# Two-layer trunk mixing differential attention, latent attention, state-space heads and gated FFN

A Trainium2 kernel in Tile, and a series of changes to it. Each change is traced through the code, then its result is given.

An opening phase interprets the string `START` letter by letter: it loads and transposes `x`, sums squares for the first norm, computes four modulation chunks into `mod[0]` and builds blocks of the relative-position bias in DRAM as `bias_d`. Each of the two layers then runs `mix` (state-space groups, latent attention, differential attention), an output product and the `Ffn` class. Most products hold operands as high and low `F32R` tiles and accumulate in PSUM banks taken from two pools, `ps_m` and `ps_a`. Dependencies follow the order in which the code reads and writes each tile; a tag with `bufs` slots makes a new tile wait until an earlier one has been released by its readers.

## The inputs

The reference program's inputs, by name, type and shape:

~~~text
x: float32 [1, 512, 1024]
c: float32 [1, 1024]
positions: int32 [1, 512]
rel_bias: float32 [32, 4]
ada_w: float32 [2, 1024, 6144]
ada_b: float32 [2, 6144]
norm_mix: float32 [2, 1024]
norm_ffn: float32 [2, 1024]
w_in: float32 [2, 1024, 8112]
da_q_norm: float32 [2, 64]
da_k_norm: float32 [2, 64]
da_lambda: float32 [2, 4, 64]
da_subln: float32 [2, 128]
mla_q_a_norm: float32 [2, 256]
mla_kv_a_norm: float32 [2, 128]
mla_w_uq: float32 [2, 256, 768]
mla_w_ukv: float32 [2, 128, 1024]
mla_q_norm: float32 [2, 96]
mla_k_norm: float32 [2, 96]
ssm_conv_w: float32 [2, 4, 2048]
ssm_conv_b: float32 [2, 2048]
ssm_dt_bias: float32 [2, 16]
ssm_a_log: float32 [2, 16]
ssm_d: float32 [2, 16]
ssm_norm: float32 [2, 1024]
w_branch_a: float32 [2, 512, 1024]
w_branch_b: float32 [2, 512, 1024]
w_branch_c: float32 [2, 1024, 1024]
w_out: float32 [2, 1024, 1024]
ffn_w_up: float32 [2, 1024, 5632]
ffn_conv_w: float32 [2, 3, 5632]
ffn_conv_b: float32 [2, 5632]
ffn_w_down: float32 [2, 2816, 1024]
~~~

## The kernel

This version passes the check below. Parts that the changes do not touch are left out, as marked.

~~~python
import math
from contextlib import ExitStack
import concourse.bass as bass
import concourse.tile as tile
from concourse import mybir
from concourse.masks import make_identity
from concourse._compat import with_exitstack
F32 = mybir.dt.float32
F32R = mybir.dt.float32r
I32 = mybir.dt.int32
AF = mybir.ActivationFunctionType
ALU = mybir.AluOpType
AX = mybir.AxisListType
PSUM = bass.MemoryType.PSUM
DRAM = bass.MemoryType.DRAM
P = 128
S = 512
T = S // P
D = 1024
KT = D // P
DEPTH = 2
EPS = 1e-6
NEG = -1.0e30
DA_H, DA_D = 4, 64
MLA_H, MLA_QK, NOPE, ROPE, MLA_V = 8, 96, 64, 32, 64
SSM_H, SSM_G, SSM_HD = 16, 4, 64
FFN = 2816
NPAIR = FFN // P
BUCKETS, MAX_DIST = 32, 128
ROPE_THETA = 10000.0
C_QA, C_KA, C_VA, C_CQ, C_CKV, C_Z, C_XBC, C_DT, C_G = 0, 512, 1024, 1536, 1792, 1952, 2976, 5024, 5040
V_NMIX, V_NFFN, V_SCW = 48, 56, 64
V_SCB, V_FCB, V_FCW = 128, 144, 188
V_QA, V_KVA, V_SUB, V_SN, V_DQ, V_DK, V_MQ, V_MK = 320, 322, 323, 324, 332, 333, 334, 335
NVEC = 336
ON_PE = ()
START = "LSSSTGTVNSNNGSNSGSSTTSGTSSGSNGSGTSSGSTT"
HOLD = 2
SEAM = ((2.3, 0.95, 3.2, 1.2), (2.5, 1.05, 2.55, 1.5))
MLA_SHAPE = (1.2, 0.8, 0.95, 1.1)
DA_SHAPE = (1.1, 1.0, 0.95, 1.1)
MLA_HEAD = (5.737, 2.613)
MLA_FILL = (1.36, 1.38, 1.44, 1.76, 2.66)
DA_HEAD = (15.262, 15.3)
DA_FILL = (6.8, 6.12, 6.2, 5.98, 4.8)
BLK = [sum(range(1, t + 1)) * P for t in range(T + 1)]
def bucket_starts():
    half = BUCKETS // 2
    starts = [float(b) for b in range(1, half + 1)]
    for b in range(half + 1, BUCKETS):
        starts.append(float(math.ceil(half * (MAX_DIST / half) ** ((b - half) / half) - 1e-9)))
    return starts
@with_exitstack
def trunk_kernel(ctx: ExitStack, tc: tile.TileContext, a: dict, out: bass.AP):
    nc = tc.nc
    cst = ctx.enter_context(tc.tile_pool(name="cst", bufs=1, reuse_waits="tile"))
    big = ctx.enter_context(tc.tile_pool(name="big", bufs=1, reuse_waits="tile"))
    wp = ctx.enter_context(tc.tile_pool(name="wp", bufs=3, reuse_waits="tile"))
    sm = ctx.enter_context(tc.tile_pool(name="sm", bufs=4, reuse_waits="tile"))
    banks = {}
    bank_scope = ctx.enter_context(ExitStack())
    def use_banks(nm, na):
        bank_scope.close()
        banks["m"] = bank_scope.enter_context(tc.tile_pool(name="ps_m", bufs=nm, space=PSUM, reuse_waits="tile"))
        banks["a"] = bank_scope.enter_context(tc.tile_pool(name="ps_a", bufs=na, space=PSUM, reuse_waits="tile"))
    use_banks(4, 4)
    dram = ctx.enter_context(tc.tile_pool(name="dram", bufs=1, space=DRAM))
    def mbank():
        return banks["m"].tile([P, 512], F32, name="mb")
    def abank():
        return banks["a"].tile([P, 512], F32, name="ab")
    def small(shape, name, bufs=4):
        return sm.tile(shape, F32, name=name, tag=name, bufs=bufs)
    ident = cst.tile([P, P], F32, name="ident")
    make_identity(nc, ident)
    ones = cst.tile([P, P], F32, name="ones")
    nc.vector.memset(ones, 1.0)
    tri = cst.tile([P, P], F32, name="tri")
    nc.gpsimd.affine_select(tri, ones, pattern=[[1, P]], compare_op=ALU.is_ge, fill=0.0, base=0, channel_multiplier=-1)
    nhalf = cst.tile([P, 9], F32, name="nhalf")
    nc.vector.memset(nhalf, -0.5)
    sel = cst.tile([P, SSM_H], F32R, name="sel")
# ... lines 83 to 90 left out
    def load(segs):
        raw = wp.tile([P, 1024], F32, name="wr", bufs=3)
# ... lines 93 to 101 left out
    LINE = 16
    uses = [0]
    def split(raw, n, pool=None, shift=0, own=0):
        if pool is None:
# ... lines 106 to 108 left out
            hi, lo = [wp.tile([P, 1024 + 3 * LINE], F32R, name=nm)[:, LINE * o:LINE * o + n] for nm, o in zip(("wh", "wl"), at)]
        else:
            hi, lo = [pool.tile([P, 1024], F32R, name=nm)[:, own:own + n] for nm in ("wh", "wl")]
# ... lines 112 to 126 left out
    def feat_groups(w, cols, nk, rhs, evac):
        st = {}
        joined = cols[1] == cols[0] + P
        def group(k0):
            n = min(4, nk - k0)
            def prep():
                rows = w[k0 * P:(k0 + n) * P, :].rearrange("(k p) c -> p k c", p=P)
                if joined:
                    raw = load([(0, (n, 256), rows[:, :, cols[0]:cols[0] + 256])])
                    view = "p (k i c) -> p i k c"
                else:
                    raw = load([(i * n * P, (n, P), rows[:, :, c:c + P]) for i, c in enumerate(cols)])
                    view = "p (i k c) -> p i k c"
                wh, wl = split(raw, n * 256)
                bg(2)
                return [x[:, 0:n * 256].rearrange(view, k=n, i=2) for x in (wh, wl)]
            def mm(weights):
                vh, vl = weights
                if k0 == 0:
                    st["banks"] = [mbank(), mbank()]
                for k in range(n):
                    xh, xl = rhs(k0 + k)
                    for i in range(2):
                        mm3(st["banks"][i], vh[:, i, k], vl[:, i, k], xh, xl, k0 + k == 0, k0 + k == nk - 1)
                    if k0 + k == nk - 1:
                        for i in range(2):
                            evac(i, st["banks"][i])
                    yield 1.28
            return prep, mm
        return [group(k0) for k0 in range(0, nk, 4)]
    def tok_groups(w, segs, hh, hl, evac):
        width = sum(n for _, n in segs)
        st = {}
        def group(half):
            def prep():
                rows = w[half * 512:(half + 1) * 512, :].rearrange("(k p) c -> p k c", p=P)
                raw = wp.tile([P, 1024], F32, name="wr", bufs=3)
                rv_, off = raw[:, 0:4 * width].rearrange("p (k c) -> p k c", k=4), 0
                for c, n in segs:
                    nc.sync.dma_start(out=rv_[:, :, off:off + n], in_=rows[:, :, c:c + n])
                    off += n
                return split(raw, 4 * width, shift=1)
            def mm(weights):
                wh, wl = weights
                if half == 0:
                    st["banks"] = [mbank().rearrange("p (t c) -> p t c", t=2) for _ in range(2)]
                for t in range(T):
                    bank = st["banks"][t // 2]
                    o = bank[:, t % 2, 0:width]
                    ts_ = slice(t * P, (t + 1) * P)
                    first, last = half == 0 and t % 2 == 0, half == 1 and t % 2 == 1
                    for k in range(4):
                        kk = 4 * half + k
                        sl = slice(k * width, (k + 1) * width)
                        nc.tensor.matmul(o, hh[:, kk, ts_], wh[:, sl], start=first and k == 0, stop=False)
                        nc.tensor.matmul(o, hh[:, kk, ts_], wl[:, sl], start=False, stop=False)
                        nc.tensor.matmul(o, hl[:, kk, ts_], wh[:, sl], start=False, stop=last and k == 3)
                    if last:
                        evac(t // 2, bank)
                    yield 1.28
            return prep, mm
        return [group(0), group(1)]
    HALF = (slice(0, S // 2), slice(S // 2, S))
    def feat_halves(w, cols, nk, rhs, evac, joint, pool=None, spare=0):
        st = {}
        def prep():
            out = []
            for k0 in range(0, nk, 4):
                n = min(4, nk - k0)
                raw = load([(0, (n, 256), w[k0 * P:(k0 + n) * P, cols[0]:cols[0] + 256].rearrange("(k p) c -> p k c", p=P))])
                out.append([x[:, 0:n * 256].rearrange("p (k i c) -> p i k c", k=n, i=2) for x in split(raw, n * 256, pool if nk - k0 <= 4 * spare else None, 1)])
            return out
        def mm(weights, h):
            if h == 0 or not joint:
                st["banks"] = [mbank(), mbank()]
            for k in range(nk):
                vh, vl = weights[k // 4]
                xh, xl = rhs(k)
                for i in range(2):
                    o = st["banks"][i][:, HALF[h]]
                    mm3(o, vh[:, i, k % 4], vl[:, i, k % 4], xh[:, HALF[h]], xl[:, HALF[h]], k == 0, k == nk - 1)
                if k == nk - 1 and not (joint and h == 0):
                    for i in range(2):
                        if joint:
                            evac(i, st["banks"][i])
                        else:
                            evac(i, st["banks"][i][:, HALF[h]], HALF[h])
                yield 0.64
        return prep, mm
    def run_halves(product):
        prep, mm = product
        weights = prep()
        for h in range(2):
            for _ in mm(weights, h):
                pass
    def latent_product(l, pool, hh, hl):
        width = 432
        def group(g):
            rows = a["w_in"][l][g * 256:(g + 1) * 256, :].rearrange("(k p) c -> p k c", p=P)
            raw = wp.tile([P, 1024], F32, name="wr", bufs=3)
            rv_ = raw[:, 0:2 * width].rearrange("p (k c) -> p k c", k=2)
            nc.sync.dma_start(out=rv_[:, :, 0:416], in_=rows[:, :, C_CQ:C_CQ + 416])
            nc.sync.dma_start(out=rv_[:, :, 416:width], in_=rows[:, :, C_DT:C_DT + 16])
            return split(raw, 2 * width, pool if g == 3 else None, 1, 0 if l else LINE)
        def prep():
            return [group(g) for g in range(3)]
        def mm(weights, h):
            if h == 0:
                weights.append(group(3))
            banks = [mbank(), mbank()]
            for k in range(KT):
                wh, wl = weights[k // 2]
                sl = slice(k % 2 * width, (k % 2 + 1) * width)
                for ti in range(2):
                    ts_ = slice((2 * h + ti) * P, (2 * h + ti + 1) * P)
                    o = banks[ti][:, 0:width]
                    nc.tensor.matmul(o, hh[:, k, ts_], wh[:, sl], start=k == 0, stop=False)
                    nc.tensor.matmul(o, hh[:, k, ts_], wl[:, sl], start=False, stop=False)
                    nc.tensor.matmul(o, hl[:, k, ts_], wh[:, sl], start=False, stop=k == KT - 1)
                if k == KT - 1:
                    if h == 0:
                        cqs.append(latp.tile([P, 2, 256], F32, name="lat0"))
                        cqs.append(latp.tile([P, 2, 256], F32, name="lat1"))
                    for ti in range(2):
                        nc.scalar.activation(cqs[-2 + h][:, ti], banks[ti][:, 0:256], AF.Copy)
                        nc.vector.tensor_copy(out=ckr[:, 2 * h + ti], in_=banks[ti][:, 256:width])
                yield 1.1
        return prep, mm
# ... lines 255 to 260 left out
    def seam(last, norm, first, us):
# ... lines 262 to 289 left out
        hold[0] = HOLD
    def run_groups(groups):
        for prep, mm in groups:
            for _ in mm(prep()):
                pass
    def lin_feat(*args):
        run_groups(feat_groups(*args))
    def lin_tok(*args):
        run_groups(tok_groups(*args))
    vec = [cst.tile([P, NVEC], F32, name=f"vec{l}") for l in range(DEPTH)]
    rowv = [{} for _ in range(DEPTH)]
    def mod_vectors(l, vp):
        r1 = vp.tile([P, P], F32, name="r1")
        def rows(r, src, n):
            nc.sync.dma_start(out=r1[r:r + n, :], in_=src)
# ... lines 305 to 313 left out
    def vectors(l, vp):
        r2 = vp.tile([P, P], F32, name="r2")
        r3 = vp.tile([P, P], F32, name="r3")
        nc.vector.memset(r3, 1.0)
        def rows(t, r, src, n):
            nc.sync.dma_start(out=t[r:r + n, :], in_=src)
        rv = rowv[l]
        for nm, key in (("dtb", "ssm_dt_bias"), ("alog", "ssm_a_log"), ("dvec", "ssm_d")):
            t_ = cst.tile([P, SSM_H], F32, name=nm)
# ... lines 323 to 350 left out
        lp = vp.tile([P, 4, DA_D], F32, name="lp")
        nc.sync.dma_start(out=lp, in_=a["da_lambda"][l:l + 1].rearrange("o a d -> o (a d)").broadcast_to([P, 4 * DA_D]))
        pr = vp.tile([P, 2, DA_D], F32, name="pr")
        lpv = lp.rearrange("p (a b) d -> p a b d", b=2)
        nc.vector.tensor_tensor(out=pr, in0=lpv[:, :, 0], in1=lpv[:, :, 1], op=ALU.mult)
        lsum = vp.tile([P, 2], F32, name="lsum")
        nc.vector.tensor_reduce(out=lsum, in_=pr, axis=AX.X, op=ALU.add)
        nc.scalar.activation(lsum, lsum, AF.Exp)
        lam = cst.tile([P, 1], F32, name="lam")
# ... lines 360 to 362 left out
        for nm, key in (("q", "mla_q_norm"), ("k", "mla_k_norm")):
            w32 = cst.tile([P, ROPE], F32, name=f"w32{nm}")
            nc.sync.dma_start(out=w32, in_=a[key][l:l + 1, NOPE:MLA_QK].broadcast_to([P, ROPE]))
            rv["w" + nm] = w32
    sin = cst.tile([P, T, ROPE // 2], F32, name="sin")
    cos = cst.tile([P, T, ROPE // 2], F32, name="cos")
    def rotary(vp):
        pos_i = vp.tile([P, T], I32, name="pos_i")
        nc.sync.dma_start(out=pos_i, in_=a["positions"].rearrange("o (t p) -> p (o t)", p=P))
        pos_q = vp.tile([P, T], F32, name="pos_q")
        nc.vector.tensor_copy(out=pos_q, in_=pos_i)
        freq = vp.tile([P, ROPE // 2], F32, name="freq")
# ... lines 375 to 377 left out
        ang = vp.tile([P, T, half], F32, name="ang")
        nc.vector.tensor_tensor(out=ang, in0=pos_q.unsqueeze(2).broadcast_to([P, T, half]),
                                in1=freq.unsqueeze(1).broadcast_to([P, T, half]), op=ALU.mult)
        turns = vp.tile([P, T, half], F32, name="turns")
# ... lines 382 to 395 left out
    c_act = cst.tile([P, KT], F32, name="c_act")
    def conditioning(vp):
        c8 = vp.tile([KT, P], F32, name="c8")
        nc.sync.dma_start(out=c8, in_=a["c"].rearrange("o (k p) -> (o k) p", p=P))
        cps = abank()
        nc.tensor.transpose(out=cps[:, 0:KT], in_=c8, identity=ident[0:KT, 0:KT])
        c_half = vp.tile([P, KT], F32, name="c_half")
        nc.vector.tensor_scalar(out=c_half, in0=cps[:, 0:KT], scalar1=0.5, scalar2=None, op0=ALU.mult)
        nc.scalar.activation(c_act, c_half, AF.Tanh)
        nc.vector.scalar_tensor_tensor(out=c_act, in0=c_act, scalar=1.0, in1=c_half, op0=ALU.add, op1=ALU.mult)
# ... lines 406 to 409 left out
    def transpose_x(x_tok, xT):
        for k in range(KT):
            xp = abank()
            for t in range(T):
                nc.tensor.transpose(out=xp[:, t * P:(t + 1) * P], in_=x_tok[:, t, k * P:(k + 1) * P], identity=ident)
            nc.any.tensor_copy(out=xT[:, k], in_=xp)
            yield
    mod = [cst.tile([P, 48], F32, name=f"mod{l}") for l in range(DEPTH)]
    def mod_steps(l, j, pool=None):
        acc = []
        width = 2 if pool else 1
        def step(s):
            if s == 0:
                acc.append(pool.tile([P, 512], F32, name="macc", bufs=3) if pool else sm.tile([P, 512], F32, name="macc", bufs=2))
            src = a["ada_w"][l][s * width * P:(s + 1) * width * P, j * 512:(j + 1) * 512].rearrange("(k p) c -> p k c", p=P)
            if pool:
                raw = pool.tile([P, 1024], F32, name="wm0", bufs=8)
                nc.sync.dma_start(out=raw.rearrange("p (k c) -> p k c", k=2), in_=src)
            else:
                raw = wp.tile([P, 512], F32, name="wg", bufs=2)
                nc.sync.dma_start(out=raw, in_=src[:, 0])
            def pin(ins):
                tc.keep_in_program_order(ins)
            for k in range(width):
                kk = width * s + k
                rk = raw[:, k * 512:(k + 1) * 512]
                if kk == 0:
                    ins = nc.vector.tensor_scalar(out=acc[0], in0=rk, scalar1=c_act[:, 0:1], scalar2=None, op0=ALU.mult)
                else:
                    ins = nc.vector.scalar_tensor_tensor(out=acc[0], in0=rk, scalar=c_act[:, kk:kk + 1], in1=acc[0],
                                                         op0=ALU.mult, op1=ALU.add)
                pin(ins)
        def total():
            mp = mbank()
            for q in range(4):
                ins = nc.tensor.transpose(out=mp[:, q * P:(q + 1) * P], in_=acc[0][:, q * P:(q + 1) * P], identity=ident)
                if pool:
                    tc.keep_in_program_order(ins)
            cs_ = slice(4 * j, 4 * j + 4)
            tot = small([P, 4], "modsum", 2)
            nc.vector.tensor_reduce(out=tot, in_=mp.rearrange("p (q r) -> p q r", q=4), axis=AX.X, op=ALU.add)
# ... lines 451 to 458 left out
    def mod_steps_pe(l, j, pool):
        st = {}
        n = KT // 2
        def step(s):
            if s == 0:
                st["bank"] = mbank()
            raw = pool.tile([P, 1024], F32, name="wm0", bufs=8)
            src = a["ada_w"][l][2 * s * P:2 * (s + 1) * P, j * 512:(j + 1) * 512].rearrange("(k p) c -> p k c", p=P)
            nc.sync.dma_start(out=raw.rearrange("p (k c) -> p k c", k=2), in_=src)
            for k in range(2):
                kk = 2 * s + k
                for q in range(4):
                    tc.keep_in_program_order(nc.tensor.matmul(
                        st["bank"][:, q:q + 1], raw[:, k * 512 + q * P:k * 512 + (q + 1) * P], c_act[:, kk:kk + 1],
                        start=kk == 0 and q == 0, stop=kk == KT - 1 and q == 3))
            if s == n - 1:
                cs_ = slice(4 * j, 4 * j + 4)
                nc.vector.tensor_tensor(out=mod[l][:, cs_], in0=st["bank"][:, 0:4], in1=vec[l][:, cs_], op=ALU.add)
        return [lambda s=s: step(s) for s in range(n)]
    def mod_queue(l, chunks):
        out, late = [], None
# ... lines 480 to 484 left out
    bias_d = dram.tile([P, DA_H, BLK[T]], F32, name="bias_d")
    x_d = dram.tile([P, KT, S], F32, name="x_d")
    QG = P // BUCKETS
    NJ = P // (DA_H * QG)
    early, SLOW, DEEP = [], (4, 6), 1
    BIAS = [(t, g) for t in range(T)[::-1] for g in range(4)]
    SOON = BIAS[:8]
    NC = 2 * QG * DA_H
    ORDER = (7, 1, 3, 5, 0, 2, 4, 6)
    def rel_tables(bp, ip):
        pk_i = ip.tile([P, S], I32, name="pk_i")
        nc.sync.dma_start(out=pk_i, in_=a["positions"].broadcast_to([P, S]))
        tab = ip.tile([P, DA_H], F32, name="tab")
        nc.sync.dma_start(out=tab, in_=a["rel_bias"].unsqueeze(0).broadcast_to([QG, BUCKETS, DA_H]))
        lr = bp.tile([P, 2, 2, 2, QG, DA_H], F32, name="lr")
        nc.vector.memset(lr.rearrange("p k j i q h -> p (k j i q h)"), 0.0)
        diff = ip.tile([P, P], F32, name="diff")
        nc.vector.tensor_tensor(out=diff[:, 1:P], in0=ident[:, 1:P], in1=ident[:, 0:P - 1], op=ALU.subtract)
        nc.vector.tensor_copy(out=diff[:, 0:P:BUCKETS], in_=ident[:, 0:P:BUCKETS])
        hdiff = ip.tile([P, P], F32, name="hdiff")
        nc.vector.tensor_scalar(out=hdiff, in0=diff, scalar1=0.5, scalar2=None, op0=ALU.mult)
        nc.vector.scalar_tensor_tensor(out=hdiff[:, 0:P:BUCKETS], in0=ident[:, BUCKETS - 1:P:BUCKETS], scalar=0.5,
                                       in1=hdiff[:, 0:P:BUCKETS], op0=ALU.mult, op1=ALU.add)
        st_row = ip.tile([1, QG, BUCKETS], F32, name="st_row")
        for b, x in enumerate([-1.0e9] + bucket_starts()):
            nc.vector.memset(st_row[:, :, b:b + 1], x)
        stp = abank()
        nc.tensor.matmul(stp[:, 0:1], st_row.rearrange("o i b -> o (i b)"), ones[0:1, 0:1], start=True, stop=True)
        start = ip.tile([P, 1], F32, name="start")
        nc.vector.tensor_copy(out=start, in_=stp[:, 0:1])
        pk = bp.tile([P, S], F32, name="pk")
        nc.vector.tensor_copy(out=pk, in_=pk_i)
        pq = bp.tile([P, S // QG], F32, name="pq")
        pkv = pk.rearrange("p (g i) -> p i g", i=QG)
        for i in range(QG):
            pr = slice(i * BUCKETS, (i + 1) * BUCKETS)
            nc.vector.tensor_scalar(out=pq[pr], in0=pkv[pr, i], scalar1=start[pr], scalar2=None, op0=ALU.subtract)
        pqh = bp.tile([P, S // QG], F32, name="pqh")
        nc.vector.tensor_scalar(out=pqh, in0=pq, scalar1=0.5, scalar2=None, op0=ALU.add)
        dp = abank()
        nc.tensor.matmul(dp[:, 0:DA_H], hdiff, tab, start=True, stop=True)
        nc.tensor.matmul(dp[:, DA_H:2 * DA_H], diff, tab, start=True, stop=True)
        dv = dp[:, 0:2 * DA_H].rearrange("p (k h) -> p k h", k=2)
        for i in range(QG):
            pr = slice(i * BUCKETS, (i + 1) * BUCKETS)
            for odd in range(2):
                nc.vector.tensor_copy(out=lr[pr, :, odd, odd, i], in_=dv[pr])
        return pk, pq, pqh, lr.rearrange("p k j i q h -> p k j (i q h)")
    def rel_bias(bp, tables, t, g):
        pk, pq, pqh, lr = tables
        nq = NJ * QG
        at = BIAS.index((t, g))
        signs = (0, 1, 2, 3, 5, 7) if at < len(SOON) else (0, 1, 2, 3, 5)
        n = (t + 1) * P
        def step(t, g, j):
            c, w = (t * 4 + g) * NJ + j, t * P + (P if j % 2 else g * nq + (j + 1) * QG)
            if j in SLOW:
                st = bp.tile([P, S], F32, name="sp", bufs=(DEEP + 1) * len(SLOW))
                nc.gpsimd.tensor_scalar(out=st[:, 0:w], in0=pk[:, 0:w], scalar1=pq[:, c:c + 1], scalar2=None, op0=ALU.is_le)
            else:
                st = bp.tile([P, S], F32, name="st", bufs=8)
                if j in signs:
                    nc.scalar.activation(st[:, 0:w], pk[:, 0:w], AF.Sign, bias=pqh[:, c:c + 1], scale=-1.0)
                else:
                    nc.vector.tensor_scalar(out=st[:, 0:w], in0=pk[:, 0:w], scalar1=pq[:, c:c + 1],
                                            scalar2=None, op0=ALU.is_le)
            return st[:, 0:w]
        bank = mbank() if at < len(SOON) else abank()
        while len(early) < min(len(BIAS), at + 1 + DEEP):
            early.append({j: step(*BIAS[len(early)], j) for j in SLOW})
        slow = early[at]
        sts = {j: slow[j] if j in SLOW else step(t, g, j) for j in ORDER}
        for odd in (1, 0):
            for q in range(4):
                j, own = 2 * q + odd, slice(q * NC, (q + 1) * NC)
                nc.tensor.matmul(bank[own, 0:sts[j].shape[1]], lr[:, int(j not in signs), odd], sts[j],
                                 start=odd == 1, stop=odd == 0, tile_position=(0, q * NC))
        ob = bp.tile([P, S], F32, name="ob", bufs=3)
        nc.any.tensor_copy(out=ob[:, 0:n], in_=bank[:, 0:n])
        nc.gpsimd.dma_start(out=bias_d[g * nq:(g + 1) * nq].rearrange("q h n -> (q h) n")[:, BLK[t]:BLK[t + 1]], in_=ob[:, 0:n])
    def norm_r(np_, x_tok):
        ss = small([P, T], "xss", 1)
        for t in range(T):
            sq = np_.tile([P, D], F32, name="sq")
            ins = nc.scalar.activation(sq, x_tok[:, t], AF.Square, accum_out=ss[:, t:t + 1])
            if t == 0:
                tc.keep_in_program_order(ins)
            yield
        r = rstd_of(ss, T, D, "nh")
        rb = abank()
        for t in range(T):
            nc.tensor.matmul(rb[:, t * P:(t + 1) * P], r[:, t:t + 1].broadcast_to([P, P]), ident, start=True, stop=True)
        yield rb
# ... lines 578 to 583 left out
    def norm_tiles(np_, x, l, s1, sh0, rb, hh, hl, sl, ks):
        for k in ks:
            tmp = np_.tile([P, S // 2], F32, name="tmp", bufs=3)
# ... lines 587 to 592 left out
    def h_tiles():
        return big.tile([P, KT, S], F32R, name="hh"), big.tile([P, KT, S], F32R, name="hl")
    def norm_halves(np_, x, l, v_norm, sh0, sc0):
        s1 = norm_scale(l, v_norm, sc0)
        sacc = np_.tile([P, S + 8 * (v_norm == V_NFFN)], F32, name="sacc")
        hh, hl = h_tiles()
        st = {}
        def add(ks, sl):
            for k in ks:
                if k == 0:
                    nc.scalar.activation(sacc[:, sl], x[:, k, sl], AF.Square)
                else:
                    sq = np_.tile([P, S // 2], F32, name="tmp", bufs=3)
                    nc.scalar.activation(sq, x[:, k, sl], AF.Square)
                    nc.vector.tensor_tensor(out=sacc[:, sl], in0=sacc[:, sl], in1=sq, op=ALU.add)
        def squares(h):
            add(range(KT - 4, KT), HALF[h])
# ... lines 610 to 619 left out
        def scale(h, ks):
            norm_tiles(np_, x, l, s1, sh0, st["rb"], hh, hl, HALF[h], ks)
# ... lines 622 to 624 left out
    def mix(l, x, hh, hl, ckr, cq, latp, scope):
        v, rv = vec[l], rowv[l]
        w_in = a["w_in"][l]
        def col(c):
            return v[:, c:c + 1]
        def h_rhs(k):
            return hh[:, k], hl[:, k]
        acc = {}
        def merge_groups(gate, w, y, nk):
            if "m" not in acc:
                acc["m"] = big.tile([P, KT, S], F32, name="x16")
            groups = []
            for m2 in range(4):
                def one(m2=m2):
                    gts = []
                    def gate_evac(i, bank):
                        g = mp.tile([P, S], F32, name="g", bufs=4)
# ... lines 642 to 657 left out
        mp = scope.enter_context(tc.tile_pool(name=f"mix{l}", bufs=1, reuse_waits="tile"))
        def y_tiles():
            h = mp.tile([P, S], F32R, name="yh", bufs=8)
            lo = mp.tile([P, S], F32R, name="yl", bufs=8)
            return h, lo
        ssd_scope = ExitStack()
        sp = ssd = ssd_scope.enter_context(tc.tile_pool(name=f"ssd{l}", bufs=1, reuse_waits="tile"))
# ... lines 665 to 667 left out
        for t in range(T):
            for width, src, scale, dst in ((256, cq[t // 2][:, t % 2], 1.0 / math.sqrt(2.0), lss[:, t, 0:1]),
                                           (P, ckr[:, t, 0:P], 1.0, lss[:, t, 1:2]),
                                           (ROPE, ckr[:, t, P:P + ROPE], 1.0, krss[:, t:t + 1])):
                jk = mp.tile([P, S], F32, name="g", bufs=4)
# ... lines 673 to 677 left out
        def latents():
# ... lines 679 to 685 left out
            for k, tp in enumerate(turned):
                lat.append(latp.tile([P, S], F32, name=f"lat{k}"))
                nc.scalar.activation(lat[k], tp, AF.Copy, scale=col((V_QA, V_QA + 1, V_KVA)[k]))
        n16 = T * SSM_H
        dt = ssd.tile([P, T, SSM_H], F32, name="dt")
        scratch = ssd.tile([P, 256], F32, name="yo", bufs=2).rearrange("p (i t h) -> p i t h", i=4, t=T)
# ... lines 692 to 705 left out
        da = ssd.tile([P, T, SSM_H], F32, name="da")
        nc.vector.tensor_tensor(out=da, in0=dt, in1=rv["a"].unsqueeze(1).broadcast_to([P, T, SSM_H]), op=ALU.mult)
        zeros = ssd.tile([P, S], F32, name="cb")
        nc.vector.memset(zeros, 0.0)
        cs_r = ssd.tile([P, S], F32R, name="cs_r")
        nc.vector.tensor_copy(out=cs_r, in_=zeros)
        cs, ncs, tot, ecs, te = (ssd.tile([P, T, SSM_H], F32, name=nm) for nm in ("cs", "ncs", "tot", "ecs", "te"))
# ... lines 713 to 730 left out
        with ssd_scope:
            tails = []
            for g in range(SSM_G):
                hd = slice(4 * g, 4 * g + 4)
                def conv(tile_i, bank):
                    u = sp.tile([P, S], F32, name="u", bufs=3)
# ... lines 737 to 741 left out
                    r_ = sp.tile([P, S], F32, name="cv", bufs=7)
# ... lines 743 to 757 left out
                sz = sp.tile([P, T, 256], F32, name="sz", bufs=2)
# ... lines 759 to 763 left out
                xdt = sp.tile([P, T, 256], F32, name="xdt")
                y = sp.tile([P, T, 256], F32, name="y")
# ... lines 766 to 777 left out
                bmt = sp.tile([P, T - 1, P], F32, name="bmt")
# ... lines 779 to 786 left out
                cb = sp.tile([P, S], F32, name="cb")
                nc.vector.tensor_tensor(out=cb.rearrange("p (c l) -> p c l", c=T), in0=cbp.rearrange("p (c l) -> p c l", c=T),
                                        in1=tri.unsqueeze(1).broadcast_to([P, T, P]), op=ALU.mult)
                xte = sp.tile([P, T - 1, 256], F32, name="xte")
# ... lines 791 to 794 left out
                prev = sp.tile([P, T - 1, 256], F32, name="prev")
# ... lines 796 to 806 left out
                for r in range(4):
# ... lines 808 to 810 left out
                    dec = sp.tile([P, T, P], F32, name="dec", bufs=3)
# ... lines 812 to 821 left out
                for c in range(1, T):
                    op_ = abank()
                    nc.tensor.matmul(op_[:, 0:256], cmT[:, c * P:(c + 1) * P], prev[:, c - 1], start=True, stop=True)
                    yo = sp.tile([P, 256], F32, name="yo", bufs=2)
# ... lines 826 to 831 left out
                for c in range(T):
                    jk = sp.tile([P, 256], F32, name="yo", bufs=2)
# ... lines 834 to 856 left out
        with ExitStack() as att:
            ap = att.enter_context(tc.tile_pool(name=f"att{l}", bufs=1, reuse_waits="tile"))
            att.enter_context(tc.manual_schedule(engines={mybir.EngineType.PE}))
            inner = att.enter_context(ExitStack())
            mla = inner.enter_context(tc.tile_pool(name=f"mla{l}", bufs=1, reuse_waits="tile"))
            todo, ahead, owed = [], [], [0.0]
            def feed(groups):
                todo.extend(groups)
                while len(ahead) < min(2, len(todo)):
# ... lines 866 to 880 left out
            o_feat = [ap.tile([P, S], F32, name=f"o_feat{i}") for i in range(MLA_H // 2)]
            half = ROPE // 2
            for nm in "qk":
                w32 = rv["w" + nm]
                tc_ = mla.tile([P, T, ROPE], F32, name=f"C{nm}")
                ts_ = mla.tile([P, T, ROPE], F32, name=f"S{nm}")
# ... lines 887 to 893 left out
            def rope(x, n, cc, ss_, o):
                t1 = mla.tile([P, 4, ROPE], F32, name="rt1")
                t2 = mla.tile([P, 4, ROPE], F32, name="rt2")
# ... lines 897 to 904 left out
            krr = mla.tile([P, T, ROPE], F32, name="krr")
            rope(ckr[:, :, P:P + ROPE], 0, rv["Ck"], rv["Sk"], krr)
            pairs = {}
            def mla_load(pr):
                raw = mla.tile([P, 640], F32, name="wm")
# ... lines 910 to 913 left out
            def mla_q(pr, tt):
                if tt == 0:
                    pairs[pr]["qn"] = mla.tile([P, T, 2, MLA_QK], F32, name="qn")
# ... lines 917 to 925 left out
                sq = mla.tile([P, S], F32, name="sb", bufs=4)[:, 0:4 * MLA_QK].rearrange("p (t c) -> p t c", t=2).rearrange("p t (h d) -> p t h d", h=2)
# ... lines 927 to 934 left out
            def mla_kv(pr, tt):
                if tt == 0:
                    pairs[pr]["kn"] = mla.tile([P, T, 2, MLA_QK], F32, name="kn")
                    pairs[pr]["v"] = mla.tile([P, T, P], F32, name="vv", bufs=2)
# ... lines 939 to 945 left out
                sq = mla.tile([P, S], F32, name="sb", bufs=4)[:, 0:4 * MLA_QK].rearrange("p (t c) -> p t c", t=2).rearrange("p t (h d) -> p t h d", h=2)[..., 0:NOPE]
# ... lines 947 to 957 left out
            def mla_transpose(pr, h, nm):
# ... lines 959 to 962 left out
                hi = mla.tile([MLA_QK, S], F32R, name=nm + "h", bufs=2)
                lo = mla.tile([MLA_QK, S], F32R, name=nm + "l", bufs=2)
# ... lines 965 to 968 left out
            zeros = mla.tile([P, S], F32, name="sb", bufs=4)
            nc.vector.memset(zeros, 0.0)
            cmask = mla.tile([P, S], F32, name="cmask")
            nc.gpsimd.affine_select(cmask, zeros, pattern=[[-1, S]], compare_op=ALU.is_ge, fill=NEG, base=S - P,
                                    channel_multiplier=1)
            def weights_T(sb, n):
                tp = abank()
                for j in range(n // P):
                    nc.tensor.transpose(out=tp[:, j * P:(j + 1) * P], in_=sb[:, j * P:(j + 1) * P], identity=ident)
                pT = ap.tile([P, S], F32, name="pT", bufs=3)
                nc.any.tensor_copy(out=pT[:, 0:n], in_=tp[:, 0:n])
                return pT
            def mla_unit(pr, h, t):
                n = (t + 1) * P
                st = {}
                def scores():
                    s_ps = abank()
                    (qh, ql), (kh, kl) = pairs[pr]["qn", h], pairs[pr]["kn", h]
                    mm3(s_ps[:, 0:n], qh[:, t * P:n], ql[:, t * P:n], kh[:, 0:n], kl[:, 0:n], True, True)
                    sb = mla.tile([P, S], F32, name="sb", bufs=4)
                    mx = small([P, 1], "mx")
                    nc.vector.tensor_tensor_reduce(out=sb[:, 0:n], in0=s_ps[:, 0:n], in1=cmask[:, S - n:S], scale=-1.0,
                                                   scalar=3.0e38, op0=ALU.add, op1=ALU.min, accum_out=mx)
                    sums = small([P, 1], "sums")
                    nc.scalar.activation(sb[:, 0:n], sb[:, 0:n], AF.Exp, bias=mx, scale=-1.0, accum_out=sums)
                    nc.vector.reciprocal(out=sums, in_=sums)
                    nc.vector.tensor_scalar(out=sb[:, 0:n], in0=sb[:, 0:n], scalar1=sums, scalar2=None, op0=ALU.mult)
                    st["sb"] = sb
                def turn():
                    st["pT"] = weights_T(st["sb"], n)
                def values():
                    if t == 0:
                        pairs[pr]["o"] = abank()
                    po, vv = pairs[pr]["o"], pairs[pr]["v"]
                    own = slice(h * MLA_V, (h + 1) * MLA_V)
                    for j in range(t + 1):
                        nc.tensor.matmul(po[:, t * P:n], vv[:, j], st["pT"][:, j * P:(j + 1) * P],
                                         start=j == 0, stop=j == t)
                    if t == T - 1:
                        nc.any.tensor_copy(out=o_feat[pr][own], in_=po[own])
                return scores, turn, values
            def run(units, events, amounts, lag, later={}):
                n = len(units)
                for u in range(n + lag[1]):
                    for f in events.get(u, ()):
                        f()
                    if u < n:
                        units[u][0]()
                    fill(amounts(u) / 2)
                    for f in later.get(u, ()):
                        f()
                    if 0 <= u - lag[0] < n:
                        units[u - lag[0]][1]()
                    fill(amounts(u) / 2)
                    if 0 <= u - lag[1] < n:
                        units[u - lag[1]][2]()
# ... lines 1025 to 1058 left out
            dap = inner.enter_context(tc.tile_pool(name=f"da{l}", bufs=1, reuse_waits="tile"))
# ... lines 1060 to 1062 left out
            blank = dap.tile([P, S], F32, name="sb", bufs=4)
            nc.vector.memset(blank, 0.0)
            kls = []
            for m in range(2):
                kls.append(dap.tile([P, S], F32R, name=f"kl{m}"))
                nc.vector.tensor_copy(out=kls[m][maps[1 - m]], in_=blank[maps[1 - m]])
            def da_groups(h):
                heads[h]["qk"] = qkn = dap.tile([P, T, 256], F32, name="qkn")
                def qk_evac(tt, bank):
                    raw = qkn[:, 2 * tt:2 * tt + 2]
                    nc.scalar.activation(raw, bank, AF.Copy)
                    sq = dap.tile([P, 2, 256], F32, name="sq2", bufs=2)
# ... lines 1075 to 1082 left out
                if h % 2 == 0:
                    heads[h]["v"] = heads[h + 1]["v"] = va = dap.tile([P, T, 256], F32, name="tok4", bufs=2)
# ... lines 1085 to 1088 left out
            def da_transpose(h, i):
# ... lines 1090 to 1096 left out
                for m, own in enumerate(maps):
                    other = maps[1 - m]
                    o = dap.tile([P, S], F32R, name=f"qk{i}{m}")
# ... lines 1100 to 1105 left out
            def da_unit(h, t):
                n = (t + 1) * P
                hd = heads[h]
                def scores():
                    bt = dap.tile([P, S], F32, name="bt", bufs=3)
# ... lines 1111 to 1115 left out
                    for m in range(2):
# ... lines 1117 to 1121 left out
                        sb = dap.tile([P, S], F32, name="sb", bufs=4)
# ... lines 1123 to 1133 left out
                def turn():
                    hd["T", t] = weights_T(hd["w", t], n)
                def values():
                    if t == 0:
                        hd["o"] = abank()
                    po, pT = hd["o"], hd["T", t]
                    for j in range(t + 1):
                        nc.tensor.matmul(po[:, t * P:n], pT[:, j * P:(j + 1) * P],
                                         hd["v"][:, j, (h % 2) * P:(h % 2 + 1) * P], start=j == 0, stop=j == t)
                    if t == T - 1:
                        sq = dap.tile([P, T, P], F32, name="sq2", bufs=2)
                        pov = po.rearrange("p (t c) -> p t c", t=T)
                        nc.scalar.activation(sq, pov, AF.Square)
                        ss = small([P, T], "oss", 3)
                        nc.vector.tensor_reduce(out=ss, in_=sq, axis=AX.X, op=ALU.add)
                        r_ = rstd_of(ss, T, 128.0, "on")
                        hd["on"] = dap.tile([P, T, P], F32, name="on", bufs=1)
                        nc.vector.tensor_tensor(out=hd["on"], in0=pov, in1=r_.unsqueeze(2).broadcast_to([P, T, P]), op=ALU.mult)
# ... lines 1152 to 1184 left out
    def out_products(l, mo, m_, extra):
        mh = mo.tile([P, KT, S], F32R, name="mh")
        ml = mo.tile([P, KT, S], F32R, name="ml")
# ... lines 1188 to 1190 left out
        xn = big.tile([P, KT, S], F32, name="x16")
# ... lines 1192 to 1194 left out
        for n2 in range(4):
            nc.sync.dma_start(out=xn[:, 2 * n2:2 * n2 + 2], in_=x_d[:, 2 * n2:2 * n2 + 2])
            def evac(i, bank, sl=slice(0, S), n2=n2):
                n = 2 * n2 + i
                nc.vector.scalar_tensor_tensor(out=xn[:, n, sl], in0=bank, scalar=mod[l][:, 16 + n:17 + n], in1=xn[:, n, sl],
# ... lines 1200 to 1206 left out
    class Ffn:
        def __init__(self, l, x, hh, hl, up):
            self.l, self.x, self.hh, self.hl, self.up, self.us = l, x, hh, hl, up, {}
        def rhs(self, k):
            return self.hh[:, k], self.hl[:, k]
        def up_args(self, p2, side):
            l, v = self.l, vec[self.l]
            def evac(i, bank):
                ti = side * NPAIR + p2 + i
                u = self.up.tile([P, S], F32, name="fu", bufs=6)
# ... lines 1217 to 1228 left out
        def run(self, fp, extra):
            l, x = self.l, self.x
            last = []
            for p0, p1 in ((0, 12), (12, NPAIR)):
                gs = []
                for p2 in range(p0, p1, 2):
# ... lines 1235 to 1237 left out
                    for i in range(2):
                        u = self.us[0, i]
                        nc.vector.tensor_tensor(out=u, in0=u, in1=self.us[1, i], op=ALU.mult)
                        gh = fp.tile([P, S], F32R, name="gh", bufs=13)
                        gl = fp.tile([P, S], F32R, name="gl", bufs=13)
# ... lines 1243 to 1245 left out
                for n2 in range(4):
                    def evac(i, bank, sl=slice(0, S), n2=n2):
                        n = 2 * n2 + i
                        nc.vector.scalar_tensor_tensor(out=x[:, n, sl], in0=bank, scalar=mod[l][:, 40 + n:41 + n], in1=x[:, n, sl],
# ... lines 1250 to 1256 left out
    def finish(last, x):
# ... lines 1258 to 1261 left out
        with tc.tile_pool(name="fin", bufs=1, side="right", reuse_waits="tile") as op:
            ot = op.tile([P, T, D], F32, name="ot")
            def turn(t, k0, k1):
                tp = abank()
                for k in range(k0, k1):
                    nc.tensor.transpose(out=tp[:, (k - k0) * P:(k - k0 + 1) * P], in_=x[:, k, t * P:(t + 1) * P], identity=ident)
                nc.any.tensor_copy(out=ot[:, t, k0 * P:k1 * P], in_=tp[:, 0:(k1 - k0) * P])
            with tc.manual_schedule(engines={mybir.EngineType.PE}):
                for h in range(2):
                    products = mm(weights, h)
                    ts_ = (2 * h, 2 * h + 1)
                    take(products, 2.5)
# ... lines 1274 to 1285 left out
    keep = ctx.enter_context(tc.tile_pool(name="keep", bufs=1, reuse_waits="tile"))
    bias_scope = ExitStack()
    bp = bias_scope.enter_context(tc.tile_pool(name="bias", bufs=1, reuse_waits="tile"))
    norm_scope = ExitStack()
    np_ = norm_scope.enter_context(tc.tile_pool(name="norm0", bufs=1, reuse_waits="tile"))
    ip = norm_scope.enter_context(tc.tile_pool(name="init", bufs=1, reuse_waits="tile"))
    conditioning(np_)
    tables = rel_tables(bp, ip)
    first = [f for j in (0, 2, 1, 3) for f in (mod_steps_pe if j in ON_PE else mod_steps)(0, j, ip)]
    x_tok = ip.tile([P, T, D], F32, name="x_tok")
    xT = big.tile([P, KT, S], F32, name="x16")
    groups = list(BIAS)
    turn, rows = transpose_x(x_tok, xT), norm_r(np_, x_tok)
    for what in START:
        if what == "L":
            load_x(x_tok)
# ... lines 1302 to 1307 left out
        elif what == "S":
            first.pop(0)()
        else:
            rel_bias(bp, tables, *groups.pop(0))
    hh, hl = h_tiles()
    s1 = norm_scale(0, V_NMIX, 8)
    for h in range(2):
        norm_tiles(np_, xT, 0, s1, 0, rb, hh, hl, HALF[h], range(KT))
    vectors(0, np_)
    rotary(np_)
    norm_scope.close()
    latp = ctx.enter_context(tc.tile_pool(name="lat", bufs=1, side="right", reuse_waits="tile"))
    ckr = keep.tile([P, T, 176], F32, name="ckr")
    cqs = []
    with tc.tile_pool(name="wx", bufs=1, reuse_waits="tile") as pool:
        prep, mm = latent_product(0, pool, hh, hl)
        weights = prep()
        for h in range(2):
            for _ in mm(weights, h):
                if groups:
                    rel_bias(bp, tables, *groups.pop(0))
    bias_scope.close()
    for l in range(DEPTH):
        mp_scope = ExitStack()
        merged = mix(l, xT, hh, hl, ckr, cqs[-2:], latp, mp_scope)
        right = norm_scope.enter_context(tc.tile_pool(name=f"up{l}", bufs=1, side="right", reuse_waits="tile"))
        np_scope = ExitStack()
        np_ = np_scope.enter_context(tc.tile_pool(name=f"norm{l}a", bufs=1, side="right", reuse_waits="tile"))
        mo = mp_scope.enter_context(tc.tile_pool(name=f"out{l}", bufs=1, reuse_waits="tile"))
        extra = np_scope.enter_context(tc.tile_pool(name=f"wo{l}", bufs=1, side="right", reuse_waits="tile"))
        xT, last = out_products(l, mo, merged, extra)
        hh, hl, norm = norm_halves(np_, xT, l, V_NFFN, 24, 32)
        ffn = Ffn(l, xT, hh, hl, right)
        seam(last, norm, feat_halves(*ffn.up_args(0, 0), True), SEAM[0])
        np_scope.close()
        mp_scope.close()
        fp = np_scope.enter_context(tc.tile_pool(name=f"ffn{l}", bufs=1, reuse_waits="tile"))
        if l + 1 < DEPTH:
            np_ = np_scope.enter_context(tc.tile_pool(name=f"norm{l}b", bufs=1, side="right", reuse_waits="tile"))
# ... lines 1347 to 1349 left out
            extra = np_scope.enter_context(tc.tile_pool(name=f"wd{l}", bufs=3, side="right", reuse_waits="tile"))
            last = ffn.run(fp, extra)
            bg(len(steps))
            hh, hl, norm = norm_halves(np_, xT, l + 1, V_NMIX, 0, 8)
            seam(last, norm, latent_product(l + 1, extra, hh, hl), SEAM[1])
        else:
# ... lines 1356 to 1358 left out
_INS = ['x', 'c', 'positions', 'rel_bias', 'ada_w', 'ada_b', 'norm_mix', 'norm_ffn', 'w_in',
# ... lines 1360 to 1363 left out
def kernel(**inputs):
# ... lines 1365 to 1371 left out
    for name in _INS:
        arr = _np.ascontiguousarray(inputs[name])
        arrays[f"in_{name}_dram"] = arr
        args[name] = nc.dram_tensor(f"in_{name}_dram", arr.shape, _mybir.dt.from_np(arr.dtype), kind="ExternalInput").ap()
    o = nc.dram_tensor("out_0_dram", (1, S, D), _mybir.dt.float32, kind="ExternalOutput").ap()
# ... lines 1377 to 1381 left out
~~~

## The check

Each version is built for the chip and then run in the instruction-level simulator with its race detector on. The run must end, and the outputs must be finite and agree with the reference within bounds. A version can fail by a data race (a PSUM bank conflict among them), a semaphore race, a deadlock, NaN or inf, wrong values, a read of memory that it has not written, or a refusal by the build. The simulator fills memory that was never written with NaN and refuses most reads of bytes that still belong to an earlier tile. Tile gives a tile its slot at its first write; tiles of one tag take their slots in the order in which the code first writes them, while other ready work may be reordered; a deadlock over slots is found when the kernel is built.

## Change 1, to the kernel above

~~~diff
--- before.py
+++ after.py
@@ -34,7 +34,9 @@
 V_QA, V_KVA, V_SUB, V_SN, V_DQ, V_DK, V_MQ, V_MK = 320, 322, 323, 324, 332, 333, 334, 335
 NVEC = 336
 ON_PE = ()
-START = "LSSSTGTVNSNNGSNSGSSTTSGTSSGSNGSGTSSGSTT"
+START = "SSSLSVSMGSTTNSSSMgGTTNSSTTNSSMTTNgGSNSgGSMg"
+BESIDE = ("", "G", "", "Gg", "", "Gg", "", "Gg",
+          "Gg", "Gg", "Gg", "Gg", "VGg", "RGg", "Gg", "Gg")
 HOLD = 2
 SEAM = ((2.3, 0.95, 3.2, 1.2), (2.5, 1.05, 2.55, 1.5))
 MLA_SHAPE = (1.2, 0.8, 0.95, 1.1)
~~~

The START string that orders the opening work is rewritten, with V after the fourth S and new letters M and g, and a BESIDE tuple is added. Two things are to be checked: whether vec[0] is written before the mod_steps step that completes a chunk first reads it, and whether every letter of START reaches a branch that draws first, turn, rows and groups as intended.

With `pool=ip`, `width = 2 if pool else 1` is two, and `kk = width * s + k` covers KT = 8, so a chunk takes four steps, s = 0 to 3. `first` begins with chunk j = 0. Three S letters only accumulate into `acc[0]`; the fourth finishes with `total()`, for columns `slice(4 * j, 4 * j + 4)` = 0:4, and that is the step that reads `vec[0]`. V stands for `mod_vectors`, which fills those columns.

The new string opens `SSSLSVS`, with four S before V, where `LSSSTGTV` had three. Dependencies come from program order, so the read at the fourth S has no earlier writer to wait for and takes bytes of `vec[0]` that nothing has written.

The letter chain ends in a bare `else:` with `rel_bias(bp, tables, *groups.pop(0))`, and the diff adds no branch for M or g. Four M, four G and four g therefore pop 12 of 16 groups. That is a misrouting, but the first M is the eighth letter and the failing S the fifth, so the read of `vec[0]` is met first.

Verdict: it reads memory that it has not written, or goes out of bounds.

Result: the version read memory that it had not written, or went out of bounds.

~~~text
RuntimeError: Attempt to read data for sbuf tensor vec0_89 (id: 11) accessed memory that's uninitialized
~~~

## Change 2, to the kernel above

~~~diff
--- before.py
+++ after.py
@@ -34,7 +34,7 @@
 V_QA, V_KVA, V_SUB, V_SN, V_DQ, V_DK, V_MQ, V_MK = 320, 322, 323, 324, 332, 333, 334, 335
 NVEC = 336
 ON_PE = ()
-START = "LSSSTGTVNSNNGSNSGSSTTSGTSSGSNGSGTSSGSTT"
+START = "LSSSTGTVNGSNNGSNSGGSGSTTSGTSGSGSGNGGSGTSGSGSGTT"
 HOLD = 2
 SEAM = ((2.3, 0.95, 3.2, 1.2), (2.5, 1.05, 2.55, 1.5))
 MLA_SHAPE = (1.2, 0.8, 0.95, 1.1)
@@ -420,7 +420,7 @@
         width = 2 if pool else 1
         def step(s):
             if s == 0:
-                acc.append(pool.tile([P, 512], F32, name="macc", bufs=3) if pool else sm.tile([P, 512], F32, name="macc", bufs=2))
+                acc.append(pool.tile([P, 512], F32, name="macc", bufs=4) if pool else sm.tile([P, 512], F32, name="macc", bufs=2))
             src = a["ada_w"][l][s * width * P:(s + 1) * width * P, j * 512:(j + 1) * 512].rearrange("(k p) c -> p k c", p=P)
             if pool:
                 raw = pool.tile([P, 1024], F32, name="wm0", bufs=8)
@@ -486,15 +486,14 @@
     x_d = dram.tile([P, KT, S], F32, name="x_d")
     QG = P // BUCKETS
     NJ = P // (DA_H * QG)
-    early, SLOW, DEEP = [], (4, 6), 1
-    BIAS = [(t, g) for t in range(T)[::-1] for g in range(4)]
-    SOON = BIAS[:8]
+    NSIGN = 5
+    early, ahead, SLOW, DEEP = [], [0], (6,), 1
     NC = 2 * QG * DA_H
     ORDER = (7, 1, 3, 5, 0, 2, 4, 6)
-    def rel_tables(bp, ip):
-        pk_i = ip.tile([P, S], I32, name="pk_i")
+    def rel_tables(bp):
+        pk_i = bp.tile([P, S], I32, name="pk_i")
         nc.sync.dma_start(out=pk_i, in_=a["positions"].broadcast_to([P, S]))
-        tab = ip.tile([P, DA_H], F32, name="tab")
+        tab = bp.tile([P, DA_H], F32, name="tab")
         nc.sync.dma_start(out=tab, in_=a["rel_bias"].unsqueeze(0).broadcast_to([QG, BUCKETS, DA_H]))
         lr = bp.tile([P, 2, 2, 2, QG, DA_H], F32, name="lr")
         nc.vector.memset(lr.rearrange("p k j i q h -> p (k j i q h)"), 0.0)
@@ -510,7 +509,7 @@
             nc.vector.memset(st_row[:, :, b:b + 1], x)
         stp = abank()
         nc.tensor.matmul(stp[:, 0:1], st_row.rearrange("o i b -> o (i b)"), ones[0:1, 0:1], start=True, stop=True)
-        start = ip.tile([P, 1], F32, name="start")
+        start = bp.tile([P, 1], F32, name="start")
         nc.vector.tensor_copy(out=start, in_=stp[:, 0:1])
         pk = bp.tile([P, S], F32, name="pk")
         nc.vector.tensor_copy(out=pk, in_=pk_i)
@@ -533,31 +532,30 @@
     def rel_bias(bp, tables, t, g):
         pk, pq, pqh, lr = tables
         nq = NJ * QG
-        at = BIAS.index((t, g))
-        signs = (0, 1, 2, 3, 5, 7) if at < len(SOON) else (0, 1, 2, 3, 5)
         n = (t + 1) * P
         def step(t, g, j):
             c, w = (t * 4 + g) * NJ + j, t * P + (P if j % 2 else g * nq + (j + 1) * QG)
             if j in SLOW:
-                st = bp.tile([P, S], F32, name="sp", bufs=(DEEP + 1) * len(SLOW))
+                st = bp.tile([P, S], F32, name="sp", bufs=DEEP * len(SLOW) + 1)
                 nc.gpsimd.tensor_scalar(out=st[:, 0:w], in0=pk[:, 0:w], scalar1=pq[:, c:c + 1], scalar2=None, op0=ALU.is_le)
             else:
                 st = bp.tile([P, S], F32, name="st", bufs=8)
-                if j in signs:
+                if j < NSIGN:
                     nc.scalar.activation(st[:, 0:w], pk[:, 0:w], AF.Sign, bias=pqh[:, c:c + 1], scale=-1.0)
                 else:
                     nc.vector.tensor_scalar(out=st[:, 0:w], in0=pk[:, 0:w], scalar1=pq[:, c:c + 1],
                                             scalar2=None, op0=ALU.is_le)
             return st[:, 0:w]
-        bank = mbank() if at < len(SOON) else abank()
-        while len(early) < min(len(BIAS), at + 1 + DEEP):
-            early.append({j: step(*BIAS[len(early)], j) for j in SLOW})
-        slow = early[at]
+        bank = mbank()
+        while ahead[0] < min(4 * T, 4 * t + g + 1 + DEEP):
+            early.append({j: step(ahead[0] // 4, ahead[0] % 4, j) for j in SLOW})
+            ahead[0] += 1
+        slow = early.pop(0)
         sts = {j: slow[j] if j in SLOW else step(t, g, j) for j in ORDER}
         for odd in (1, 0):
             for q in range(4):
                 j, own = 2 * q + odd, slice(q * NC, (q + 1) * NC)
-                nc.tensor.matmul(bank[own, 0:sts[j].shape[1]], lr[:, int(j not in signs), odd], sts[j],
+                nc.tensor.matmul(bank[own, 0:sts[j].shape[1]], lr[:, int(j >= NSIGN), odd], sts[j],
                                  start=odd == 1, stop=odd == 0, tile_position=(0, q * NC))
         ob = bp.tile([P, S], F32, name="ob", bufs=3)
         nc.any.tensor_copy(out=ob[:, 0:n], in_=bank[:, 0:n])
@@ -1283,18 +1281,16 @@
                 for t in (2, 3):
                     turn(t, KT - 2, KT)
                 nc.sync.dma_start(out=ov[:, 2:4, (KT - 2) * P:], in_=ot[:, 2:4, (KT - 2) * P:])
-    keep = ctx.enter_context(tc.tile_pool(name="keep", bufs=1, reuse_waits="tile"))
-    bias_scope = ExitStack()
-    bp = bias_scope.enter_context(tc.tile_pool(name="bias", bufs=1, reuse_waits="tile"))
     norm_scope = ExitStack()
     np_ = norm_scope.enter_context(tc.tile_pool(name="norm0", bufs=1, reuse_waits="tile"))
     ip = norm_scope.enter_context(tc.tile_pool(name="init", bufs=1, reuse_waits="tile"))
+    bp = norm_scope.enter_context(tc.tile_pool(name="bias", bufs=1, reuse_waits="tile"))
     conditioning(np_)
-    tables = rel_tables(bp, ip)
+    tables = rel_tables(bp)
     first = [f for j in (0, 2, 1, 3) for f in (mod_steps_pe if j in ON_PE else mod_steps)(0, j, ip)]
     x_tok = ip.tile([P, T, D], F32, name="x_tok")
     xT = big.tile([P, KT, S], F32, name="x16")
-    groups = list(BIAS)
+    groups = [(t, g) for t in range(T) for g in range(BUCKETS // NJ)]
     turn, rows = transpose_x(x_tok, xT), norm_r(np_, x_tok)
     for what in START:
         if what == "L":
@@ -1316,17 +1312,12 @@
     vectors(0, np_)
     rotary(np_)
     norm_scope.close()
+    keep = ctx.enter_context(tc.tile_pool(name="keep", bufs=1, reuse_waits="tile"))
     latp = ctx.enter_context(tc.tile_pool(name="lat", bufs=1, side="right", reuse_waits="tile"))
     ckr = keep.tile([P, T, 176], F32, name="ckr")
     cqs = []
     with tc.tile_pool(name="wx", bufs=1, reuse_waits="tile") as pool:
-        prep, mm = latent_product(0, pool, hh, hl)
-        weights = prep()
-        for h in range(2):
-            for _ in mm(weights, h):
-                if groups:
-                    rel_bias(bp, tables, *groups.pop(0))
-    bias_scope.close()
+        run_halves(latent_product(0, pool, hh, hl))
     for l in range(DEPTH):
         mp_scope = ExitStack()
         merged = mix(l, xT, hh, hl, ckr, cqs[-2:], latp, mp_scope)
~~~

All bias blocks are now built in ascending order during START, from a bias pool inside norm_scope, with one gpsimd step per block and rel_bias always using mbank(). Two things are to be checked: whether the sp slots and the early list keep each gpsimd tile paired with its block until its matmul, and whether START holds a G for every entry of groups before norm_scope.close().

`SLOW` is `(6,)` and `DEEP` is 1, so `bufs=DEEP * len(SLOW) + 1` gives "sp" two slots. Block b = 4t + g first runs `while ahead[0] < min(4 * T, 4 * t + g + 1 + DEEP)`: block 0 appends the steps of blocks 0 and 1, each later call appends block b + 1, and the last appends none. `groups` ascends in the same 4t + g order and `early.pop(0)` takes the front, so block b receives its own tile. When the tile of b + 1 is written, only b's is unread; that of b - 1 was read by a matmul issued in the previous call. Two slots suffice, and no release needs a later instruction.

NJ = 128 // 16 = 8 and `BUCKETS // NJ` = 4, so `groups` has 16 entries. `START` now holds 16 G, with 16 S for four chunks of four steps, 8 T for KT and 5 N for the T + 1 yields of `norm_r`. All 16 blocks of `bias_d` are issued while `bp` is open. The remaining `ip.tile` calls in `rel_tables` resolve to the enclosing `ip`, assigned before the call.

Verdict: it passes the check.

Result: the version passed the check.

## Change 3, on top of change 2

~~~diff
--- before.py
+++ after.py
@@ -34,7 +34,7 @@
 V_QA, V_KVA, V_SUB, V_SN, V_DQ, V_DK, V_MQ, V_MK = 320, 322, 323, 324, 332, 333, 334, 335
 NVEC = 336
 ON_PE = ()
-START = "LSSSTGTVNGSNNGSNSGGSGSTTSGTSGSGSGNGGSGTSGSGSGTT"
+START = "LSSSTGTVNSNNGSNSGSSTTSGTSSGSNGSGTSSGSTT"
 HOLD = 2
 SEAM = ((2.3, 0.95, 3.2, 1.2), (2.5, 1.05, 2.55, 1.5))
 MLA_SHAPE = (1.2, 0.8, 0.95, 1.1)
@@ -497,14 +497,14 @@
         nc.sync.dma_start(out=tab, in_=a["rel_bias"].unsqueeze(0).broadcast_to([QG, BUCKETS, DA_H]))
         lr = bp.tile([P, 2, 2, 2, QG, DA_H], F32, name="lr")
         nc.vector.memset(lr.rearrange("p k j i q h -> p (k j i q h)"), 0.0)
-        diff = ip.tile([P, P], F32, name="diff")
+        diff = bp.tile([P, P], F32, name="diff")
         nc.vector.tensor_tensor(out=diff[:, 1:P], in0=ident[:, 1:P], in1=ident[:, 0:P - 1], op=ALU.subtract)
         nc.vector.tensor_copy(out=diff[:, 0:P:BUCKETS], in_=ident[:, 0:P:BUCKETS])
-        hdiff = ip.tile([P, P], F32, name="hdiff")
+        hdiff = bp.tile([P, P], F32, name="hdiff")
         nc.vector.tensor_scalar(out=hdiff, in0=diff, scalar1=0.5, scalar2=None, op0=ALU.mult)
         nc.vector.scalar_tensor_tensor(out=hdiff[:, 0:P:BUCKETS], in0=ident[:, BUCKETS - 1:P:BUCKETS], scalar=0.5,
                                        in1=hdiff[:, 0:P:BUCKETS], op0=ALU.mult, op1=ALU.add)
-        st_row = ip.tile([1, QG, BUCKETS], F32, name="st_row")
+        st_row = bp.tile([1, QG, BUCKETS], F32, name="st_row")
         for b, x in enumerate([-1.0e9] + bucket_starts()):
             nc.vector.memset(st_row[:, :, b:b + 1], x)
         stp = abank()
~~~

The tiles diff, hdiff and st_row move from the ip pool to bp, and START returns to its earlier string. Two things are to be checked: whether diff, hdiff and st_row keep their bytes in bp until the matmuls of rel_tables have read them, and whether the G letters of START empty groups so that every block of bias_d is written before attention reads it.

`bp` has `bufs=1`, and "diff", "hdiff" and "st_row" are separate names, so each has a slot of its own. Their last readers, the matmul into `stp` and the two into `dp`, stand in `rel_tables` itself, and `bp` stays open until `norm_scope.close()`. The three tiles keep their bytes until they have been read.

`groups` is `[(t, g) for t in range(T) for g in range(BUCKETS // NJ)]`, which is 4 × 4 = 16 blocks in ascending t. The string now in `START` has eight G letters, and each pops one entry, so the loop builds (0, 0) to (1, 3). The version it starts from runs the latent product as `run_halves(latent_product(0, pool, hh, hl))`, and `run_halves` only calls `prep` and steps through `mm`; the other eight entries stay in the list.

`rel_bias` stores into `BLK[t]:BLK[t + 1]`, and BLK is 0, 128, 384, 768, 1280. Columns 384:1280 of `bias_d` are unwritten for every row and head. The differential attention units at t = 2 and t = 3 need those columns and fetch the NaN fill.

Verdict: it produces NaN or inf.

Result: the version produced NaN or inf.

~~~text
NonfiniteError: bias_d_96 has 49152 nan elements, 100%
~~~

## Change 4, to the kernel above

~~~diff
--- before.py
+++ after.py
@@ -34,7 +34,7 @@
 V_QA, V_KVA, V_SUB, V_SN, V_DQ, V_DK, V_MQ, V_MK = 320, 322, 323, 324, 332, 333, 334, 335
 NVEC = 336
 ON_PE = ()
-START = "LSSSTGTVNSNNGSNSGSSTTSGTSSGSNGSGTSSGSTT"
+START = "LSSSTGTVNGSNNGSNSGSGSTTSTSGSGSNGSTSSTT"
 HOLD = 2
 SEAM = ((2.3, 0.95, 3.2, 1.2), (2.5, 1.05, 2.55, 1.5))
 MLA_SHAPE = (1.2, 0.8, 0.95, 1.1)
~~~

Only START changes, so that the opening loads, transposes, norm rows, modulation steps and bias blocks are issued in another order. Two things are to be checked: whether the mbank() slots shared by rel_bias and mod_steps come free in the new order, and whether the S letters run every step in first so that all the mod[0] columns norm_scale needs are written.

"mb" has four slots. `rel_bias` takes one with `mbank()` for each of its first eight blocks and copies it out into `ob` in the same call; `total()` takes one and reduces it into `tot` in the same step. The new string has eight G, all within `SOON`. Each bank's readers are issued before the next letter is handled, so no bank waits on a later letter and the slots come free.

`first` chains the chunks j = 0, 2, 1, 3. With `pool=ip`, `width` is 2, so each chunk of KT = 8 takes four steps, and the result for columns `slice(4 * j, 4 * j + 4)` comes with the fourth. Four chunks need 16 S letters. The new string has 3 before V, 5 more up to the first `TT`, then 4 up to the fifth N and 3 after it: 15.

The step left in `first` is s = 3 of chunk j = 3, so `mod[0][:, 12:16]` is never written. Right after the loop, `norm_scale(0, V_NMIX, 8)` takes its eight scale columns from column 8, 8:16, and reads four that hold nothing.

Verdict: it reads memory that it has not written, or goes out of bounds.

Result: the version read memory that it had not written, or went out of bounds.

~~~text
RuntimeError: Attempt to read data for sbuf tensor mod0_94 (id: 16) accessed memory that's uninitialized
~~~

## Change 5, to the kernel above

~~~diff
--- before.py
+++ after.py
@@ -997,15 +997,19 @@
                 def turn():
                     st["pT"] = weights_T(st["sb"], n)
                 def values():
+                    pairs[pr]["pT", h] = st["pT"]
+                    if h == 0:
+                        return
                     if t == 0:
                         pairs[pr]["o"] = abank()
                     po, vv = pairs[pr]["o"], pairs[pr]["v"]
-                    own = slice(h * MLA_V, (h + 1) * MLA_V)
                     for j in range(t + 1):
-                        nc.tensor.matmul(po[:, t * P:n], vv[:, j], st["pT"][:, j * P:(j + 1) * P],
-                                         start=j == 0, stop=j == t)
+                        for i in range(2):
+                            own = slice(i * MLA_V, (i + 1) * MLA_V)
+                            nc.tensor.matmul(po[own, t * P:n], vv[:, j, own], pairs[pr]["pT", i][:, j * P:(j + 1) * P],
+                                             start=j == 0, stop=j == t)
                     if t == T - 1:
-                        nc.any.tensor_copy(out=o_feat[pr][own], in_=po[own])
+                        nc.any.tensor_copy(out=o_feat[pr], in_=po)
                 return scores, turn, values
             def run(units, events, amounts, lag, later={}):
                 n = len(units)
~~~

The MLA values stage now stores each head's pT and, at the second head, multiplies both heads into separate partition halves of one bank, copied out whole. Two things are to be checked: whether pairs[pr]["pT", 0] still holds the tile of the same t when the h == 1 unit reads it, and whether start=True on one half of po leaves the other half's accumulation intact.

In the kernel above, each head's unit at t == 0 rebinds the single key `pairs[pr]["o"]`, every matmul writes all 128 partitions of `po[:, t * P:n]`, and the copy waits for t == T - 1. That gives right values only if one head runs all its t, starting at 0 and ending at 3, before the other starts; were head 1 first, it would now find no stored pT for head 0 and the build would stop. With head 0 first, `pairs[pr]["pT", h] = st["pT"]` is bound four times for h == 0, since its key has no t, and ends on the t = 3 tile.

Head 1's units then read it at t = 0, 1, 2 and 3. For i = 0 and t < 3, the matmuls use the weights of query block 3, cut to key blocks 0 to t, in place of block t. All 512 columns of that tile are written, so the numbers are finite.

The halves 0:64 and 64:128 cover different quadrants. The Trainium skill's page "PSUM — Partial Sum Buffer" limits the clearing of a first matmul to the bank in the quadrants written, so the other half's accumulation stands. Head 0's rows of `o_feat[pr]` are wrong in three query blocks of four.

Verdict: it gives wrong values.

Result: the version gave wrong values.

~~~text
output 0 (1, 512, 1024): relative error 8.424e-01 (under 2e-2 is asked for); farthest at (0, 358, 983): -56.47517395019531 for 27.456363677978516
~~~
